# A change to a kernel

A Trainium2 kernel in raw Bass for eight cores. Each change is traced through the code before it is run; then its result is given, and at the end why.

## The inputs

From the reference program:

~~~python
D_MODEL = 1024
BATCH = 16
SEQ = 2048
DEPTH = 2
DEC_BATCH = 8
DEC_SEQ = 16
PAST_LEN = 2048
CHUNK = 64
Q_BLOCK = 128
A_HEADS = 4
A_HALF_DIM = 64
A_QK_DIM = 2 * A_HALF_DIM
A_V_DIM = 2 * A_HALF_DIM
A_WIDTH = A_HEADS * A_V_DIM
LAMBDA_INIT_0 = 0.2
N_BUCKETS = 32
MAX_DISTANCE = 128
B_GROUPS = 4
B_GROUP_DIM = 128
B_WIDTH = B_GROUPS * B_GROUP_DIM
B_CHUNK = 128
L0_SIZES = [A_HEADS * A_QK_DIM, A_HEADS * A_QK_DIM, A_WIDTH, A_WIDTH, B_WIDTH, B_WIDTH, B_WIDTH]
L0_SPLITS = [int(s) for s in np.cumsum(L0_SIZES)[:-1]]
L0_IN = int(sum(L0_SIZES))
C_WIDTH = D_MODEL
CONV_WIDTH = 31
L1_IN = 3 * C_WIDTH
RMS_EPS = 1e-6
LN_EPS = 1e-5
def setup_inputs(seed: int = 0) -> dict:
    key = jax.random.key(seed)
    ks = jax.random.split(key, 26)
    def nrm(k, shape, s):
        return jax.random.normal(k, shape, jnp.float32) * s
    return {
        "x_prompt": nrm(ks[0], (BATCH, SEQ, D_MODEL), 1.0),
        "x_sample": nrm(ks[1], (DEC_BATCH, DEC_SEQ, D_MODEL), 1.0),
        "cache_k0": nrm(ks[2], (DEC_BATCH, PAST_LEN, A_HEADS, A_QK_DIM), 1.0),
        "cache_v0": nrm(ks[3], (DEC_BATCH, PAST_LEN, A_HEADS, A_V_DIM), 1.0),
        "state_conv1": nrm(ks[4], (DEC_BATCH, CONV_WIDTH - 1, C_WIDTH), 0.5),
        "rel_bias": nrm(ks[5], (N_BUCKETS, A_HEADS), 0.5),
        "norm_g0": 1.0 + nrm(ks[6], (D_MODEL,), 0.02),
        "w_in0": nrm(ks[7], (D_MODEL, L0_IN), D_MODEL ** -0.5),
        "lambda_q1": nrm(ks[8], (A_HALF_DIM,), 0.1),
        "lambda_k1": nrm(ks[9], (A_HALF_DIM,), 0.1),
        "lambda_q2": nrm(ks[10], (A_HALF_DIM,), 0.1),
        "lambda_k2": nrm(ks[11], (A_HALF_DIM,), 0.1),
        "subln_g0": 1.0 + nrm(ks[12], (A_V_DIM,), 0.02),
        "gv_ln_g0": 1.0 + nrm(ks[13], (B_GROUPS, B_GROUP_DIM), 0.02),
        "gv_ln_b0": nrm(ks[14], (B_GROUPS, B_GROUP_DIM), 0.02),
        "w_s0": nrm(ks[15], (B_GROUPS, B_CHUNK, B_CHUNK), B_CHUNK ** -0.5),
        "b_s0": 1.0 + nrm(ks[16], (B_GROUPS, B_CHUNK), 0.1),
        "w_out0": nrm(ks[17], (A_WIDTH + B_WIDTH, D_MODEL), (A_WIDTH + B_WIDTH) ** -0.5),
        "norm_g1": 1.0 + nrm(ks[18], (D_MODEL,), 0.02),
        "w_in1": nrm(ks[19], (D_MODEL, L1_IN), D_MODEL ** -0.5),
        "w_dw1": nrm(ks[20], (CONV_WIDTH, C_WIDTH), CONV_WIDTH ** -0.5),
        "b_dw1": nrm(ks[21], (C_WIDTH,), 0.02),
        "conv_ln_g1": 1.0 + nrm(ks[22], (C_WIDTH,), 0.02),
        "conv_ln_b1": nrm(ks[23], (C_WIDTH,), 0.02),
        "w_out1": nrm(ks[24], (C_WIDTH, D_MODEL), C_WIDTH ** -0.5),
        "final_g": 1.0 + nrm(ks[25], (D_MODEL,), 0.02),
    }
~~~

## The kernel

This version passes the check below. Parts that the changes do not touch are left out, as marked.

~~~python
import math
from contextlib import ExitStack
import numpy as np
import concourse.bass as bass
import concourse.mybir as mybir
from concourse.bass_utils import run_bass_kernel_spmd
F32 = mybir.dt.float32
BF16 = mybir.dt.bfloat16
AF = mybir.ActivationFunctionType
ALU = mybir.AluOpType
AX = mybir.AxisListType
NCORES = 8
D = 1024
SEQ = 2048
NTILE = SEQ // 128
NT = 33
SAMPLE = 4
NSAMPLE = 16
NEG = -80000.0
GC = 0.7978845608028654
P_BANKS = ("pA", "pB")
S_BANKS = ("pS0", "pS1", "pM")
NPT = 5
PITCH = SEQ + 32
class Seen:
    def __init__(self, engine):
        self.engine = engine
        self.value = {}
    def wait_ge(self, sem, value):
        if value > self.value.get(id(sem), 0):
            self.value[id(sem)] = value
            self.engine.wait_ge(sem, value)
def prompt_tile(n):
    return n if n < SAMPLE else n - 1
def seq_of(n):
    return prompt_tile(n) // NTILE
def rows_of(n):
    t = prompt_tile(n) % NTILE
    return slice(t * 128, (t + 1) * 128)
def blocks_of(n):
    return 17 if n == SAMPLE else prompt_tile(n) % NTILE + 1
def width_of(n):
    return NSAMPLE if n == SAMPLE else 128
def key_slot(n, j):
    if n == SAMPLE or seq_of(n) == 0:
        return j
    return 16 if j == 0 else j - 1
def position(t):
    return t if t < SAMPLE else t + 1
def make_groups():
    groups, t = [[SAMPLE, position(0)]], 1
    for size in (4, 4, 4, 3, 4, 4, 4, 4):
        groups.append([position(k) for k in range(t, t + size)])
        t += size
    return groups
GROUPS = make_groups()
NG = len(GROUPS)
ENDS = [0, 4, NG - 1]
def tiles_of(g):
    return GROUPS[g]
def offset_of(g, i):
    return sum(width_of(n) for n in GROUPS[g][:i])
def tokens_of(g):
    return offset_of(g, len(GROUPS[g]))
def number_of(g, i):
    return sum(len(x) for x in GROUPS[:g]) + i
def segments(g):
    if g == 0:
        return [(2, 0, 0, NSAMPLE), (0, 0, NSAMPLE, 128)]
    t = prompt_tile(GROUPS[g][0])
    return [(t // NTILE, t % NTILE * 128, 0, tokens_of(g))]
def segments_upto(s):
    return sum(len(segments(k // 8)) for k in range(s % 3, s + 1, 3))
def ends_sequence(g):
    return g in ENDS
def kept_rows(g):
    return NSAMPLE if g == 0 else 30
def work_order():
    out = [("X", n, 0) for n in range(3)]
    out.extend([("A0", 0, 0), ("SETB", 0, 0), ("A0c", 0, 0), ("A0b", 0, 0), ("A0", 1, 0), ("A0c", 1, 0), ("A0b", 1, 0)])
    out.extend((k, n, 0) for k in ("K", "V", "Q") for n in range(2))
    out.extend((k, 0, 0) for k in ("G2", "SETN", "G2b", "G1", "SETW", "G2c", "SETC", "G0", "G1b", "G2d", "G3", "ZV"))
    out.append(("QK", 0, (0, 0)))
    for n in range(NT):
# ... lines 85 to 128 left out
        if n == NT - 1:
            beside = [("PREP", 0, 0), ("N1L", 0, 0), ("N1L", 0, 1), ("POST", n - 1, 3), ("FIN", n - 1, 0), ("FINb", n - 1, 0)]
            beside.extend([("CW", 0, 0), ("N1", 0, 0), ("N1L", 1, 0), ("N1", 0, 1), ("N1L", 1, 1), ("OT", n - 1, 0), ("G4", n, 0), ("G4b", n, 0)])
            beside.extend([("NB", 0, 0), ("W1B", 0, 0), ("CW", 0, 1), ("N1", 1, 0), ("N1L", 1, 2), ("NB", 0, 1), ("O", n - 1, 0), ("CW", 0, 2), ("N1", 1, 1)])
            beside.extend([("N1L", 1, 3), ("NB", 1, 0), ("O", n - 1, 1), ("CW", 0, 3), ("N1", 1, 2), ("NB", 1, 1), ("CW", 0, 4), ("N1", 1, 3), ("NB", 1, 2)])
            beside.extend([("CW", 0, 5), ("CW", 0, 6), ("CW", 0, 7), ("NB", 1, 3)])
        slots = spread(beside, n)
        nq = len(chunks(n))
        for h in range(4):
            for q in range(nq):
                out.extend(slots[h * nq + q])
                if h > 0 and q == min(1, nq - 1):
                    out.append(("POST", n, h - 1))
                if q + 1 < nq:
                    out.append(("QK", n, (h, q + 1)))
                elif h < 3:
                    out.append(("QK", n, (h + 1, 0)))
                elif n + 1 < NT:
                    out.append(("QK", n + 1, (0, 0)))
            out.append(("PV", n, h))
    last = NT - 1
    out.extend([("POST", last, 3), ("FIN", last, 0)])
    closing = {0: [("ONES", 0, 0)], 1: [("FINb", last, 0)], 3: [("OT", last, 0)], 4: [("O", last, 0), ("O", last, 1), ("WO1", 0, 0)], 6: [("PASS2", 0, 0), ("WO1", 1, 0)], 8: [("WO1", 2, 0)], 9: [("WO1", 3, 0)]}
    late = {
        4: [("P2A", 0), ("P2A", 1), ("P2C", 0)],
        5: [("P2A", 2), ("P2C", 1), ("P2B", 0), ("P2A", 3), ("P2C", 2), ("P2B", 1)],
        6: [("P2A", 4), ("P2C", 3), ("P2B", 2), ("P2A", 5), ("P2C", 4), ("P2B", 3)],
        7: [("P2A", 6), ("P2C", 5), ("P2B", 4), ("P2A", 7), ("P2C", 6), ("P2B", 5), ("XT", 0)],
        8: [("P2C", 7), ("P2B", 6), ("P2B", 7), ("XT", 1), ("TL", (0, 0)), ("TL", (0, 1)), ("XT", 2)],
        9: [("TL", (1, 0)), ("TL", (1, 1)), ("XT", 3), ("TL", (2, 0))],
        10: [("TL", (2, 1)), ("TL", (3, 0)), ("TL", (3, 1))],
    }
    steps = [(g, c) for g in range(NG) for c in range(8)]
    for s in range(len(steps) + 18):
        g, c = s // 8, s % 8
        norms, tails = [], []
        for gg, key in ((g - 1, c), (g - 2, c + 8)):
            if 0 <= gg < NG:
                for kind, x in late.get(key, []):
                    i = x[0] if kind == "TL" else x
                    if kind in ("XT", "TL") and i >= len(tiles_of(gg)):
                        continue
                    if kind == "XT":
                        out.append((kind, gg, x))
                    elif kind == "TL":
                        tails.append((kind, gg, x))
                    else:
                        norms.append((kind, gg, x))
        def tail():
            if tails:
                out.append(tails.pop(0))
                _, gg, (i, j) = out[-1]
                if j == 1:
                    out.append(("TF", gg, i))
        half = len(norms) if c == 0 else (len(norms) + 1) // 2
        if s < len(steps):
            out.extend([("PB", g, c), ("PA", g, c)])
        out.extend(closing.get(s, []))
        out.extend(norms[:half])
        if c != 7:
            tail()
        if s < len(steps):
            out.append(("PG", g, c))
            if 0 < g < NG - 1:
                if 4 <= c < 4 + len(tiles_of(g + 1)):
                    out.append(("NB", g + 1, c - 4))
                if 2 <= c < 2 + len(tiles_of(g + 1)):
                    out.append(("N1", g + 1, c - 2))
                if c < len(tiles_of(g + 1)):
                    out.append(("N1L", g + 1, c))
        out.extend(norms[half:])
        tail()
        if 3 <= s < len(steps) + 3:
            out.append(("CV", *steps[s - 3]))
        if 4 <= s < len(steps) + 4:
            out.append(("ST", *steps[s - 4]))
            if steps[s - 4][1] == 7:
                out.append(("P2S", steps[s - 4][0], 0))
        while tails:
            tail()
        if c == 7 and s < len(steps) and ends_sequence(g):
            out.extend([("TRU", g, 0), ("TRU", g, 1)])
    return out
def spread(beside, n):
    cost = dict.fromkeys(("K", "V", "Q", "G0", "G1", "G2", "G3", "O"), 28)
    cost.update({"A0b": 8, "OT": 8, "NB": 8, "G4": 4})
    total = sum(cost.get(p[0], 0) for p in beside)
    nq = len(chunks(n))
    pv = 2 * blocks_of(n)
    first = max(0, (total / 4 + pv) / nq - pv)
    share = [first if q == 0 else (total / 4 - first) / (nq - 1) for q in range(nq)] if nq > 1 else [total / 4]
    slots, room, used = [], 0, 0
    rest = list(beside)
    for k in range(4 * nq):
        room += share[k % nq]
        mine = []
        while rest and (k == 4 * nq - 1 or used + cost.get(rest[0][0], 0) / 2 <= room):
            used += cost.get(rest[0][0], 0)
            mine.append(rest.pop(0))
        slots.append(mine)
    return slots
def score_pieces():
    return [(n, h, q) for n in range(NT) for h in range(4) for q in range(len(chunks(n)))]
def count_uses(order):
    used = dict.fromkeys(("pA", "pB", "pS0", "pS1", "pM", "pO0", "pO1", "pT"), 0)
    table = {}
    turn = {"P": 0, "S": 0, "T": 0}
    def use(key, bank):
        table[key] = (bank, used[bank])
        used[bank] += 1
    for piece in order:
        kind, n, x = piece
        if kind in ("A0b", "OT", "NB", "G4"):
            use(piece, "pT")
        elif kind in ("K", "V", "Q", "G0", "G1", "G2", "G3", "O"):
# ... lines 244 to 275 left out
def halves(n, q):
    j0, j1 = chunks(n)[q]
    cut = max(j0, j1 - 256 // width_of(n))
    return [(cut, j1)] + ([(j0, cut)] if cut > j0 else [])
def chunks(n):
    nb = blocks_of(n)
    step = 512 // width_of(n)
    return [(max(0, j - step), j) for j in range(nb, 0, -step)]
def build_program():
    nc = bass.Bass("TRN2", target_bir_lowering=False)
    st = ExitStack()
    def din(name, shape, dt=F32):
        return nc.dram_tensor(name, shape, dt, kind="ExternalInput")
    def dout(name, shape):
        return nc.dram_tensor(name, shape, F32, kind="ExternalOutput")
# ... lines 291 to 329 left out
    gd_d = nc.dram_tensor("gd_scr", [4, 384], F32)
    x1_d = nc.dram_tensor("x1_scr", [33, 128, D], F32)
    u_d = nc.dram_tensor("u_scr", [3, D, PITCH], BF16)
    def sem(name):
        return st.enter_context(nc.semaphore(name))
    def ps(name, shape, dt):
        return st.enter_context(nc.psum_tensor(name, shape, dt))
    def sb(name, shape, dt):
        return st.enter_context(nc.sbuf_tensor(name, shape, dt))
    cache = ExitStack()
    KS = cache.enter_context(nc.sbuf_tensor("KS", [128, 4, 17 * 128], BF16))
    VS = cache.enter_context(nc.sbuf_tensor("VS", [128, 17, 4, 130], BF16))
    cache.close()
    setup = ExitStack()
    def sbs(name, shape):
        return setup.enter_context(nc.sbuf_tensor(name, shape, F32))
# ... lines 346 to 351 left out
    flipb = setup.enter_context(nc.sbuf_tensor("flipb", [128, 128], BF16))
    nearb = setup.enter_context(nc.sbuf_tensor("nearb", [128, 2, 4, 128], BF16))
    scb = setup.enter_context(nc.sbuf_tensor("scb", [128, 8, 31], BF16))
    zero = setup.enter_context(nc.sbuf_tensor("zero", [128, 8, 32], BF16))
# ... lines 356 to 358 left out
    cols = sb("cols", [128, 5, 8], F32)
    nhalf = sb("nhalf", [128, 8], F32)
    stt = sb("stt", [128, 64], F32)
    layer0 = ExitStack()
    def sb0(name, shape, dt):
        return layer0.enter_context(nc.sbuf_tensor(name, shape, dt))
# ... lines 365 to 367 left out
    KT = sb0("KT", [128, 4, 17 * 128], BF16)
    VA = sb0("VA", [128, 17, 4, 130], BF16)
    PT = sb0("PT", [128, NPT, 2, 512], BF16)
    BT = sb0("BT", [128, 4, 2, 128], BF16)
    BTS = sb0("BTS", [128, 4, 2, NSAMPLE], BF16)
# ... lines 373 to 375 left out
    ZU = sb0("ZU", [128, 512], BF16)
    ZVB = sb0("ZVB", [128, 512], BF16)
    SGB = sb0("SGB", [128, 512], BF16)
    SGA = sb0("SGA", [128, 2, 512], BF16)
# ... lines 380 to 383 left out
    T = sb0("T", [128, 7, 512], F32)
# ... lines 385 to 389 left out
    def sb1(name, shape, dt):
        return layer1.enter_context(nc.sbuf_tensor(name, shape, dt))
    cw = sb1("cw", [128, 8, 4, 8, 32], BF16)
    w1b = sb1("w1b", [128, 3, 8, 256], BF16)
    XN = sb1("XN", [128, 2, 8, 512], BF16)
# ... lines 395 to 406 left out
    SG = sb1("SG", [128, 2, 8, 512], BF16)
    yb = sb1("yb", [128, 2, 8, 512], BF16)
    ysq = sb1("ysq", [128, 2, 512], BF16)
    mr = sb1("mr", [128, 3, 512], F32)
    t1 = sb1("t1", [128, 3, 512], F32)
# ... lines 412 to 417 left out
    pT_ = transposes.enter_context(nc.psum_tensor("pT_", [128, 1024], BF16))
# ... lines 419 to 422 left out
    NLAM = stt[:, 5:6]
# ... lines 424 to 465 left out
    mean2, std, inv_std, centered, normed, silu, c_ready = (sem(n) for n in ("mean2", "std", "inv_std", "centered", "normed", "silu", "c_ready"))
# ... lines 467 to 469 left out
    def complete(*key):
        b, k = uses[key]
        return full[b], k + 1
    def copied(*key):
        b, k = uses[key]
        return out[b], k + 1
    def free(*key):
        b, k = uses[key]
        return out[b], k
    def x_loads(n):
        return 16 * (n // 4 + 1)
    def projections_done(at):
        at.wait_ge(*complete("G3", NT - 1, 0))
    def attention_done(at):
        projections_done(at)
        at.wait_ge(pv_done, 8 * NT)
    def layer0_done(at):
        attention_done(at)
        for slot in range(4):
            at.wait_ge(x1_kept[slot], 16 * len(range(slot, NT, 4)))
        at.wait_ge(k_kept, 16 * NT)
        at.wait_ge(v_kept, 16 * NT)
        at.wait_ge(gv_kept, 16)
    tile_at = [(g, i) for g in range(NG) for i in range(len(tiles_of(g)))]
    def step_of(g, c):
        return 8 * g + c
    def piece_before(kind, g, c, back):
        s = step_of(g, c) - back
        return (kind, s // 8, s % 8) if s >= 0 else None
    def kv_slot(kind, n):
        return (0 if kind == "K" else 1) + (5 if n == 1 else 0)
    def runs(ap):
        return ap.rearrange("p dt e -> p (dt e)").rearrange("p (a e) -> p a e", e=1024)
    def bcast_rows(t, n):
        return bass.AP(t, 0, [[0, 128], [1, n]])
    def tensor_program(pe):
        at = Seen(pe)
        def input_of(n):
            return oT if n == 1 else xnT
        def project(piece, j):
            b = uses[piece][0]
            at.wait_ge(w0_in[j], 16)
            at.wait_ge(*copied("A0b", piece[1], 0))
            at.wait_ge(*free(*piece))
            for dt in range(8):
                mm = pe.matmul(bank[b][:, :], input_of(piece[1])[:, dt, :], w0[:, j, dt, :], start=dt == 0, stop=dt == 7)
            mm.then_inc(full[b], 1)
        def transpose8(piece, source):
            at.wait_ge(*free(*piece))
            for a in range(8):
                tr = pe.transpose(pT_[:, a * 128 : (a + 1) * 128], source[:, a * 128 : (a + 1) * 128], idb[:, :])
            tr.then_inc(full["pT"], 1)
        def project_transposed(piece, j):
            b = uses[piece][0]
            at.wait_ge(w0_in[j], 16)
            at.wait_ge(*copied("A0b", piece[1], 0))
            at.wait_ge(*free(*piece))
            for h in range(4):
                for dt in range(8):
                    mm = pe.matmul(bank[b][:, h * 128 : (h + 1) * 128], w0[:, j, dt, h * 128 : (h + 1) * 128], input_of(piece[1])[:, dt, :], start=dt == 0, stop=dt == 7)
            mm.then_inc(full[b], 1)
        columns = {"V": 2, "G0": 3, "G1": 4, "G2": 5, "G3": 6}
        for piece in order:
# ... lines 533 to 624 left out
            elif kind in ("PB", "PA", "PG"):
# ... lines 626 to 628 left out
                at.wait_ge(*((w1a_in[s], 32) if x < 6 else (w1b_in[s], 16)))
                at.wait_ge(*copied("NB", n, len(tiles_of(n)) - 1))
                at.wait_ge(*free(*piece))
                for dt in range(8):
# ... lines 633 to 635 left out
            elif kind == "CV":
# ... lines 637 to 647 left out
                mm.then_inc(full[b], 1)
            elif kind == "ST":
                Tn = tokens_of(n)
                at.wait_ge(ones_ready, 1)
                at.wait_ge(*copied("CV", n, x))
                at.wait_ge(*free("ST", n, "m"))
                mm = pe.matmul(bank["pO0"][:, 0:Tn], onesb[:, :], yb[:, n % 2, x, 0:Tn], start=x == 0, stop=x == 7)
                if x == 7:
                    mm.then_inc(full["pO0"], 1)
                at.wait_ge(*free("ST", n, "s"))
                mm = pe.matmul(bank["pO1"][:, 0:Tn], onesb[:, :], ysq[:, x % 2, 0:Tn], start=x == 0, stop=x == 7)
                if x == 7:
                    mm.then_inc(full["pO1"], 1)
            elif kind == "TRU":
                n_o = kept_rows(n)
                at.wait_ge(uo_ready, 8 * (ENDS.index(n) + 1))
                at.wait_ge(idf1_in, 16)
                at.wait_ge(*free(*piece))
                for cc in range(4):
                    tr = pe.transpose(bank["pM"][0:n_o, cc * 128 : (cc + 1) * 128], uo[:, x * 4 + cc, 0:n_o], idf1[:, :])
                tr.then_inc(full["pM"], 1)
            elif kind == "TL":
                i, j = x
                w = width_of(tiles_of(n)[i])
                at.wait_ge(c_ready, 8 * n + 8)
                at.wait_ge(wo1_in[j], 32)
                at.wait_ge(*free(*piece))
                b = uses[piece][0]
                for ct in range(8):
                    mm = pe.matmul(bank[b][0:w, :], yb[:, n % 2, ct, offset_of(n, i) : offset_of(n, i) + w], wo1[:, j, ct, :], start=ct == 0, stop=ct == 7)
                mm.then_inc(full[b], 1)
    def scalar_program(act):
        at = Seen(act)
        for piece in order:
            kind, n, x = piece
            if kind == "A0":
                at.wait_ge(x_in[n % 4], x_loads(n))
# ... lines 685 to 687 left out
                at.wait_ge(o_sq, 4 * (n - 2) if n > 2 else 0)
                act.activation(out=xs[:, :], in_=xg[:, n % 4, :], func=AF.Square, accum_out=stt[:, 8 + 2 * (n % 2) : 9 + 2 * (n % 2)]).then_inc(sumsq, 1)
            elif kind in ("K", "V"):
                b = uses[piece][0]
                at.wait_ge(*complete(*piece))
                if n > 1:
                    at.wait_ge(zu_ready, n)
                act.activation(out=T[:, kv_slot(kind, n), :], in_=bank[b][:, :], func=AF.Copy).then_inc(out[b], 1)
            elif kind == "Q":
                b = uses[piece][0]
# ... lines 698 to 704 left out
            elif kind == "SETC":
                at.wait_ge(lam_prod, 4)
                act.activation(out=stt[:, 2:4], in_=stt[:, 0:2], func=AF.Exp).then_inc(lam_exp, 1)
            elif kind in ("G0", "G3"):
                b = uses[piece][0]
# ... lines 710 to 713 left out
                elif n > 0:
                    at.wait_ge(*copied("G3", n - 1, 0))
                act.activation(out=T[:, 4, :], in_=bank[b][:, :], func=AF.Tanh, scale=0.5).then_inc(gate_tanh, 1)
            elif kind in ("G1", "G2"):
                b = uses[piece][0]
# ... lines 719 to 728 left out
                act.activation(out=T[:, ta, :], in_=bank[b][:, :], func=AF.Copy)
                act.activation(out=T[:, tb_, :], in_=bank[b][:, :], func=AF.Square).then_inc(out[b], 1)
            elif kind == "G1b":
                at.wait_ge(zu_poly, n + 1)
                act.activation(out=T[:, 1, :], in_=T[:, 1, :], func=AF.Tanh, scale=GC).then_inc(zu_tanh, 1)
            elif kind == "G2b":
                at.wait_ge(gv_poly, n + 1)
                act.activation(out=T[:, 3, :], in_=T[:, 3, :], func=AF.Tanh, scale=GC).then_inc(gv_tanh, 1)
            elif kind == "QK":
                h, q = x
# ... lines 739 to 743 left out
                for k, (j0, j1) in enumerate(halves(n, q)):
                    b = uses[(*piece, k)][0]
                    e = (j1 - j0) * 2 * w
                    at.wait_ge(*complete(*piece, k))
                    act.activation(out=PT[:, p % NPT, k, 0:e], in_=bank[b][:, 0:e], func=AF.Exp, scale=0.125).then_inc(out[b], 1)
            elif kind == "FIN":
                w = width_of(n)
                at.wait_ge(o_ms, n)
                at.wait_ge(*complete("A0b", min(n + 2, NT - 1), 0))
                for h in range(4):
                    at.wait_ge(*copied("PV", n, h))
                    r = slice(h * 128, (h + 1) * 128)
                    act.activation(out=xs[0:w, r], in_=T[0:w, 5 + n % 2, r], func=AF.Square, accum_out=stt[0:w, 36 + h : 37 + h]).then_inc(o_sq, 1)
            elif kind == "N1":
                k = number_of(n, x)
                projections_done(at)
                at.wait_ge(x1_in[k % 2], 16 * (k // 2 + 1))
                if k >= 2:
                    at.wait_ge(*complete("NB", *tile_at[k - 2]))
                at.wait_ge(x1_rstd, k - 1 if k > 1 else 0)
                act.activation(out=xs1[:, k % 2, :], in_=x1n[:, k % 2, :], func=AF.Square, accum_out=stt[:, 44 + 2 * (k % 2) : 45 + 2 * (k % 2)]).then_inc(x1_sumsq, 1)
            elif kind == "PASS2":
                layer0_done(at)
            elif kind == "PB":
                Tn = tokens_of(n)
                attention_done(at)
                at.wait_ge(*complete(*piece))
                if piece_before("PA", n, x, 2):
                    at.wait_ge(*copied(*piece_before("PA", n, x, 2)))
                act.activation(out=tb[:, x % 2, 0:Tn], in_=bank["pA"][:, 0:Tn], func=AF.Tanh, scale=0.5).then_inc(out["pA"], 1)
            elif kind == "PG":
                Tn = tokens_of(n)
                at.wait_ge(*complete(*piece))
                if n >= 2:
                    at.wait_ge(c_ready, 8 * (n - 2) + x + 1)
                act.activation(out=SG[:, n % 2, x, 0:Tn], in_=bank["pS0"][:, 0:Tn], func=AF.Silu).then_inc(out["pS0"], 1)
            elif kind == "CV":
                Tn = tokens_of(n)
                at.wait_ge(*complete(*piece))
                if n >= 2:
                    at.wait_ge(*complete("TL", n - 2, (len(tiles_of(n - 2)) - 1, 1)))
                at.wait_ge(o_sq, 4 * NT)
                act.activation(out=yb[:, n % 2, x, 0:Tn], in_=bank["pS1"][:, 0:Tn], func=AF.Identity, bias=cols[:, 2, x : x + 1])
                act.activation(out=ysq[:, x % 2, 0:Tn], in_=bank["pS1"][:, 0:Tn], func=AF.Square, bias=cols[:, 2, x : x + 1]).then_inc(out["pS1"], 1)
            elif kind == "P2S":
                Tn = tokens_of(n)
                at.wait_ge(full["pO0"], n + 2)
                at.wait_ge(eps_ready, 1)
                at.wait_ge(normed, 8 * n)
                act.activation(out=mr[:, 0, 0:Tn], in_=bank["pO0"][:, 0:Tn], func=AF.Copy, scale=1.0 / 1024)
                act.activation(out=mr[:, 2, 0:Tn], in_=bank["pO0"][:, 0:Tn], func=AF.Square, scale=1.0 / 1024).then_inc(out["pO0"], 1)
                at.wait_ge(*copied("ST", n, "s"))
                act.activation(out=mr[:, 1, 0:Tn], in_=mr[:, 1, 0:Tn], func=AF.Sqrt, bias=stt[:, 56:57]).then_inc(std, 1)
            elif kind == "P2C":
                Tn = tokens_of(n)
                k = step_of(n, x)
                a = t1[:, k % 3, 0:Tn]
                at.wait_ge(normed, k + 1)
                act.activation(out=a, in_=a, func=AF.Silu, scale=cols[:, 3, x : x + 1], bias=cols[:, 4, x : x + 1]).then_inc(silu, 1)
            elif kind == "TF":
                k = number_of(n, x)
                w = width_of(tiles_of(n)[x])
                at.wait_ge(*copied("TL", n, (x, 1)))
                at.wait_ge(fin_sumsq, k)
                at.wait_ge(fin_rstd, k - 1 if k > 1 else 0)
                act.activation(out=junk1[0:w, :], in_=xt[0:w, k % 4, :], func=AF.Square, accum_out=stt[0:w, 48 + 2 * (k % 2) : 49 + 2 * (k % 2)]).then_inc(fin_sumsq, 1)
    def vector_program(dve):
        at = Seen(dve)
        at.wait_ge(idf_in, 16)
        dve.tensor_copy(idb[:, :], idf[:, :]).then_inc(idb_ready, 1)
        for piece in order:
# ... lines 815 to 818 left out
            elif kind == "A0b":
                at.wait_ge(cols_in, 16)
                at.wait_ge(*complete(*piece))
                if n > 1:
                    at.wait_ge(*complete("G3", n - 1, 0))
                dve.tensor_tensor((oT if n == 1 else xnT)[:, :, :], pT_[:, :].rearrange("p (a b) -> p a b", a=8), cols[:, 0, :].unsqueeze(2).to_broadcast([128, 8, 128]), ALU.mult).then_inc(out["pT"], 1)
            elif kind == "K":
                at.wait_ge(*copied(*piece))
# ... lines 827 to 837 left out
            elif kind == "SETB":
                at.wait_ge(rb_in, 48)
                dve.tensor_tensor(rb8[:, :], rbt[:, :], rb15[:, :], ALU.subtract).then_inc(bias_prep, 1)
                at.wait_ge(bias_prep, 1)
                dve.tensor_scalar(rb8[:, :], rb8[:, :], 8.0, None, ALU.mult).then_inc(bias_prep, 1)
# ... lines 843 to 860 left out
            elif kind == "SETC":
# ... lines 862 to 871 left out
                at.wait_ge(lam_exp, 1)
                dve.tensor_tensor(stt[:, 4:5], stt[:, 3:4], stt[:, 2:3], ALU.subtract).then_inc(lam_ready, 1)
                at.wait_ge(lam_ready, 1)
                dve.tensor_scalar(NLAM, stt[:, 4:5], -0.2, None, ALU.add).then_inc(lam_ready, 1)
# ... lines 876 to 894 left out
            elif kind == "G2c":
# ... lines 896 to 901 left out
                at.wait_ge(gv_mean2, n + 1)
                dve.scalar_tensor_tensor(stt[:, 20:24], stt[:, 20:24], 1.0 / 128, stt[:, 24:28], ALU.mult, ALU.subtract).then_inc(gv_var, 1)
            elif kind == "G2d":
                at.wait_ge(gv_rstd, n + 1)
# ... lines 906 to 920 left out
            elif kind == "POST":
# ... lines 922 to 926 left out
                if n > 0:
                    at.wait_ge(*copied("PV", n - 1, x))
                dve.reciprocal(stt[0:w, r0 : r0 + 2], bank[b][0:w, 128:259:130]).then_inc(o_recip, 1)
                at.wait_ge(o_recip, 4 * n + x + 1)
                dve.tensor_tensor(stt[0:w, r0 + 1 : r0 + 2], stt[0:w, r0 + 1 : r0 + 2], stt[0:w, 5:6], ALU.mult).then_inc(o_lam, 1)
# ... lines 932 to 958 left out
            elif kind == "N1":
                k = number_of(n, x)
                at.wait_ge(x1_rstd, k + 1)
                dve.tensor_scalar(xs1[:, k % 2, :], x1n[:, k % 2, :], stt[:, 45 + 2 * (k % 2) : 46 + 2 * (k % 2)], None, ALU.mult).then_inc(x1_scaled, 1)
            elif kind == "NB":
                w = width_of(tiles_of(n)[x])
                at.wait_ge(*complete(*piece))
                if n >= 2:
                    at.wait_ge(*complete("PG", n - 2, 7))
                dve.tensor_tensor(XN[:, n % 2, :, offset_of(n, x) : offset_of(n, x) + w], pT_[:, :].rearrange("p (a b) -> p a b", a=8)[:, :, 0:w], cols[:, 1, :].unsqueeze(2).to_broadcast([128, 8, w]), ALU.mult).then_inc(out["pT"], 1)
            elif kind == "PASS2":
                layer0_done(at)
            elif kind == "PA":
                Tn = tokens_of(n)
                s = step_of(n, x)
                at.wait_ge(*complete(*piece))
                at.wait_ge(*copied("PB", n, x))
                if ends_sequence(n):
                    n_o = kept_rows(n)
                    e = NSAMPLE if n == 0 else Tn
                    if n > 0:
                        at.wait_ge(*complete("TRU", ENDS[ENDS.index(n) - 1], 1))
                    dve.scalar_tensor_tensor(uo[:, x, 0:n_o], tb[:, x % 2, e - n_o : e], 1.0, bank["pB"][:, e - n_o : e], ALU.add, ALU.mult).then_inc(uo_ready, 1)
                if s >= 3:
                    at.wait_ge(u_kept[s % 3], 16 * segments_upto(s - 3))
                dve.scalar_tensor_tensor(u[:, s % 3, 0:Tn], tb[:, x % 2, 0:Tn], 1.0, bank["pB"][:, 0:Tn], ALU.add, ALU.mult).then_inc(out["pB"], 1)
            elif kind == "P2S":
                Tn = tokens_of(n)
                at.wait_ge(full["pO1"], n + 2)
                at.wait_ge(*copied("ST", n, "m"))
                R_ = mr[:, 1, 0:Tn]
                dve.scalar_tensor_tensor(R_, bank["pO1"][:, 0:Tn], 1.0 / 1024, mr[:, 2, 0:Tn], ALU.mult, ALU.subtract).then_inc(out["pO1"], 1)
                at.wait_ge(std, n + 1)
                dve.reciprocal(R_, R_).then_inc(inv_std, 1)
            elif kind == "P2A":
                Tn = tokens_of(n)
                k = step_of(n, x)
                a = t1[:, k % 3, 0:Tn]
                at.wait_ge(c_ready, k - 2 if k > 2 else 0)
                at.wait_ge(*copied("ST", n, "m"))
                dve.tensor_tensor(a, yb[:, n % 2, x, 0:Tn], mr[:, 0, 0:Tn], ALU.subtract).then_inc(centered, 1)
                at.wait_ge(inv_std, n + 1)
                at.wait_ge(centered, k + 1)
                dve.tensor_tensor(a, a, mr[:, 1, 0:Tn], ALU.mult).then_inc(normed, 1)
            elif kind == "P2B":
                Tn = tokens_of(n)
                k = step_of(n, x)
                at.wait_ge(silu, k + 1)
                at.wait_ge(*copied("PG", n, x))
                dve.tensor_tensor(yb[:, n % 2, x, 0:Tn], t1[:, k % 3, 0:Tn], SG[:, n % 2, x, 0:Tn], ALU.mult).then_inc(c_ready, 1)
            elif kind == "TRU":
                n_o = kept_rows(n)
                at.wait_ge(*complete(*piece))
                at.wait_ge(c1_kept, 16 * ENDS.index(n))
                dve.tensor_scalar(cst[0:n_o, x * 512 : (x + 1) * 512], bank["pM"][0:n_o, :], 0.5, None, ALU.mult).then_inc(out["pM"], 1)
            elif kind == "TL":
                i, j = x
                k = number_of(n, i)
                w = width_of(tiles_of(n)[i])
                xv = xt[0:w, k % 4, j * 512 : (j + 1) * 512]
                at.wait_ge(xt_in[k % 4], 16 * (k // 4 + 1))
                at.wait_ge(*complete(*piece))
                b = uses[piece][0]
                dve.tensor_tensor(xv, xv, bank[b][0:w, :], ALU.add).then_inc(out[b], 1)
            elif kind == "TF":
                k = number_of(n, x)
                w = width_of(tiles_of(n)[x])
                at.wait_ge(fin_rstd, k + 1)
                at.wait_ge(fgb_in, 16)
                at.wait_ge(*copied("TL", n, (x, 1)))
                c = 49 + 2 * (k % 2)
                dve.scalar_tensor_tensor(xt[0:w, k % 4, :], xt[0:w, k % 4, :], stt[0:w, c : c + 1], fgb[0:w, :], ALU.mult, ALU.mult).then_inc(y_ready, 1)
            elif kind == "ZV":
                at.wait_ge(gv_ln, n + 1)
                if n > 0:
                    at.wait_ge(*complete("G4", n - 1, 0))
                dve.tensor_copy(ZVB[:, :], T[:, 3, :]).then_inc(zv_ready, 1)
    def gpsimd_program(pool):
        at = Seen(pool)
# ... lines 1038 to 1049 left out
        for piece in order:
# ... lines 1051 to 1124 left out
            elif kind == "W1":
                at.wait_ge(pv_done, 8 * (SAMPLE + 1))
                at.wait_ge(halo_kept, 48)
                s, part = (1, 0, 2)[n // 2], slice(3 * (n % 2), 3 * (n % 2) + 3)
                pool.dma_start(out=runs(w1a[:, s, :, :])[:, part, :], in_=w1av[s, :, part, :]).then_inc(w1a_in[s], 16)
            elif kind == "PREP":
                projections_done(at)
# ... lines 1132 to 1136 left out
            elif kind == "CW":
# ... lines 1138 to 1141 left out
                op.then_inc(cw_ready, 1)
            elif kind == "N1":
                k = number_of(n, x)
                c = 44 + 2 * (k % 2)
                ss, rs = stt[:, c : c + 1], stt[:, c + 1 : c + 2]
                at.wait_ge(x1_sumsq, k + 1)
                at.wait_ge(x1_scaled, k - 1 if k > 1 else 0)
                pool.tensor_scalar(rs, ss, 1.0 / 1024, 1e-6, ALU.mult, ALU.add).then_inc(x1_ms, 1)
                at.wait_ge(x1_ms, k + 1)
                pool.tensor_tensor(rs, rs, nhalf[:, 0:1], ALU.pow).then_inc(x1_rstd, 1)
            elif kind == "WO1":
                projections_done(at)
                at.wait_ge(*complete("O", NT - 1, 1))
                j, part = n // 2, slice(2 * (n % 2), 2 * (n % 2) + 2)
                pool.dma_start(out=runs(wo1[:, j, :, :])[:, part, :], in_=wout1_d.ap()[j].rearrange("a p e -> p a e")[:, part, :]).then_inc(wo1_in[j], 16)
            elif kind == "ONES":
                attention_done(at)
                pool.memset(onesb[:, :], 1.0).then_inc(ones_ready, 1)
            elif kind == "XT":
                k = number_of(n, x)
                tile = tiles_of(n)[x]
                w = width_of(tile)
                if k >= 4:
                    at.wait_ge(y_kept[k % 4], 16 * (k // 4))
                pool.dma_start(out=xt[0:w, k % 4, :], in_=x1_d.ap()[tile, 0:w, :]).then_inc(xt_in[k % 4], 16)
            elif kind == "TF":
                k = number_of(n, x)
                w = width_of(tiles_of(n)[x])
                c = 48 + 2 * (k % 2)
                ss, rs = stt[0:w, c : c + 1], stt[0:w, c + 1 : c + 2]
# ... lines 1172 to 1176 left out
    def sync_program(sp):
        at = Seen(sp)
# ... lines 1179 to 1181 left out
        sp.dma_start(out=idf[:, :], in_=cid_d.ap()).then_inc(idf_in, 16)
        sp.dma_start(out=cols[:, :, :], in_=cols_d.ap()).then_inc(cols_in, 16)
        for n in range(2):
            sp.dma_start(out=xg[:, n, :], in_=x_d.ap()[0, rows_of(n), :]).then_inc(x_in[n], 16)
# ... lines 1186 to 1196 left out
        for piece in order:
# ... lines 1198 to 1236 left out
            elif kind == "PASS2":
                layer0_done(at)
                sp.dma_start(out=idf1[:, :], in_=cid_d.ap()).then_inc(idf1_in, 16)
                sp.dma_start(out=fgb[:, :], in_=bcast_rows(fg_d, 1024)).then_inc(fgb_in, 16)
            elif kind == "N1L":
                k = number_of(n, x)
                tile = tiles_of(n)[x]
                projections_done(at)
                at.wait_ge(x1_kept[tile % 4], x_loads(tile))
                at.wait_ge(x1_scaled, k - 1 if k > 1 else 0)
                sp.dma_start(out=x1n[:, k % 2, :], in_=x1_d.ap()[tile]).then_inc(x1_in[k % 2], 16)
            elif kind == "PA":
                s = step_of(n, x)
                at.wait_ge(*copied(*piece))
                for q, t0, c0, w in segments(n):
                    sp.dma_start(out=u_d.ap()[q, x * 128 : (x + 1) * 128, 32 + t0 : 32 + t0 + w], in_=u[:, s % 3, c0 : c0 + w]).then_inc(u_kept[s % 3], 16)
            elif kind == "PG":
                s = step_of(n, x)
                attention_done(at)
                at.wait_ge(halo_kept, 48)
                at.wait_ge(u_kept[s % 3], 16 * segments_upto(s))
                if s >= 3:
                    at.wait_ge(*complete(*piece_before("CV", n, x, 3)))
                first = 0
                for q, t0, _, w in segments(n):
                    for j in range(4):
                        sp.dma_start(
                            out=U4[32 * j : 32 * j + 32, s % 3, :, first : first + w + 28],
                            in_=bass.AP(u_d, (q * D + x * 128) * PITCH + t0 + 1 + j, [[PITCH, 32], [32 * PITCH, 4], [1, w + 28]]),
                        ).then_inc(u4_in[s % 3], 16)
                    first += w + 28
            elif kind == "TF":
                k = number_of(n, x)
                tile = tiles_of(n)[x]
                at.wait_ge(y_ready, k + 1)
                if tile == SAMPLE:
                    sp.dma_start(out=ys_d.ap(), in_=xt[0:NSAMPLE, k % 4, :]).then_inc(y_kept[k % 4], 16)
                else:
                    sp.dma_start(out=y_d.ap()[seq_of(tile), rows_of(tile), :], in_=xt[:, k % 4, :]).then_inc(y_kept[k % 4], 16)
            elif kind == "TRU" and x == 1:
                at.wait_ge(*copied("TRU", n, 0))
                at.wait_ge(*copied("TRU", n, 1))
                if n == 0:
                    sp.dma_start(out=c1s_d.ap()[14:30, :], in_=cst[0:NSAMPLE, :]).then_inc(c1_kept, 16)
# ... lines 1281 to 1287 left out
        for slot in range(4):
            at.wait_ge(y_kept[slot], 16 * len(range(slot, NT, 4)))
    block = st.enter_context(nc.Block())
    block.tensor(tensor_program)
# ... lines 1292 to 1327 left out
_PROG = {}
def kernel(x_prompt, x_sample, cache_k0, cache_v0, state_conv1, rel_bias, norm_g0, w_in0,
# ... lines 1330 to 1368 left out
    R = res.results
# ... lines 1370 to 1382 left out
~~~

## The check

Each version is built for the chip and then run in the instruction-level simulator with its race detector on. The run must end, and the outputs must be finite and agree with the reference within bounds. A version can fail by a data race, a semaphore race, a deadlock, NaN or inf, wrong values, a read of memory that it has not written, or a refusal by the build. The simulator fills memory that was never written with NaN and refuses most reads of bytes that still belong to an earlier tile.

## Change 1, to the kernel above

~~~diff
--- before.py
+++ after.py
@@ -150,7 +150,7 @@
     out.extend([("POST", last, 3), ("FIN", last, 0)])
     closing = {0: [("ONES", 0, 0)], 1: [("FINb", last, 0)], 3: [("OT", last, 0)], 4: [("O", last, 0), ("O", last, 1), ("WO1", 0, 0)], 6: [("PASS2", 0, 0), ("WO1", 1, 0)], 8: [("WO1", 2, 0)], 9: [("WO1", 3, 0)]}
     late = {
-        4: [("P2A", 0), ("P2A", 1), ("P2C", 0)],
+        4: [("P2R", 0), ("P2A", 0), ("P2A", 1), ("P2C", 0)],
         5: [("P2A", 2), ("P2C", 1), ("P2B", 0), ("P2A", 3), ("P2C", 2), ("P2B", 1)],
         6: [("P2A", 4), ("P2C", 3), ("P2B", 2), ("P2A", 5), ("P2C", 4), ("P2B", 3)],
         7: [("P2A", 6), ("P2C", 5), ("P2B", 4), ("P2A", 7), ("P2C", 6), ("P2B", 5), ("XT", 0)],
@@ -159,8 +159,17 @@
         10: [("TL", (2, 1)), ("TL", (3, 0)), ("TL", (3, 1))],
     }
     steps = [(g, c) for g in range(NG) for c in range(8)]
-    for s in range(len(steps) + 18):
-        g, c = s // 8, s % 8
+    scaled_later = []
+    def tail(tails):
+        if tails:
+            out.append(tails.pop(0))
+            _, g, (i, j) = out[-1]
+            if j == 0 and scaled_later:
+                out.append(scaled_later.pop(0))
+            if j == 1:
+                out.append(("TF", g, i))
+                scaled_later.append(("TFb", g, i))
+    for s, (g, c) in enumerate(steps):
         norms, tails = [], []
         for gg, key in ((g - 1, c), (g - 2, c + 8)):
             if 0 <= gg < NG:
@@ -174,40 +183,59 @@
                         tails.append((kind, gg, x))
                     else:
                         norms.append((kind, gg, x))
-        def tail():
-            if tails:
-                out.append(tails.pop(0))
-                _, gg, (i, j) = out[-1]
-                if j == 1:
-                    out.append(("TF", gg, i))
         half = len(norms) if c == 0 else (len(norms) + 1) // 2
-        if s < len(steps):
-            out.extend([("PB", g, c), ("PA", g, c)])
+        out.extend([("PB", g, c), ("PA", g, c)])
         out.extend(closing.get(s, []))
         out.extend(norms[:half])
         if c != 7:
-            tail()
-        if s < len(steps):
-            out.append(("PG", g, c))
-            if 0 < g < NG - 1:
-                if 4 <= c < 4 + len(tiles_of(g + 1)):
-                    out.append(("NB", g + 1, c - 4))
-                if 2 <= c < 2 + len(tiles_of(g + 1)):
-                    out.append(("N1", g + 1, c - 2))
-                if c < len(tiles_of(g + 1)):
-                    out.append(("N1L", g + 1, c))
+            tail(tails)
+        out.append(("PG", g, c))
+        if 0 < g < NG - 1:
+            if 4 <= c < 4 + len(tiles_of(g + 1)):
+                out.append(("NB", g + 1, c - 4))
+            if 2 <= c < 2 + len(tiles_of(g + 1)):
+                out.append(("N1", g + 1, c - 2))
+            if c < len(tiles_of(g + 1)):
+                out.append(("N1L", g + 1, c))
         out.extend(norms[half:])
-        tail()
-        if 3 <= s < len(steps) + 3:
+        tail(tails)
+        if s >= 3:
             out.append(("CV", *steps[s - 3]))
-        if 4 <= s < len(steps) + 4:
+        if s >= 4:
             out.append(("ST", *steps[s - 4]))
             if steps[s - 4][1] == 7:
                 out.append(("P2S", steps[s - 4][0], 0))
         while tails:
-            tail()
-        if c == 7 and s < len(steps) and ends_sequence(g):
+            tail(tails)
+        if c == 7 and ends_sequence(g) and g < NG - 1:
             out.extend([("TRU", g, 0), ("TRU", g, 1)])
+    e, p = NG - 1, NG - 2
+    out.extend([("CV", e, 5), ("ST", e, 4), ("P2C", p, 7), ("P2B", p, 6), ("P2B", p, 7), ("CV", e, 6), ("ST", e, 5), ("XT", p, 1), ("XT", p, 2), ("CV", e, 7), ("ST", e, 6)])
+    tails = [("TL", p, (i, j)) for i in range(len(tiles_of(p))) for j in range(2)]
+    tail(tails)
+    out.extend([("ST", e, 7), ("P2S", e, 0)])
+    tail(tails)
+    out.extend([("TRU", e, 0), ("XT", p, 3), ("TRU", e, 1)])
+    tail(tails)
+    for part in range(2):
+        out.append(("P2R", e, part))
+        chain = []
+        for x in range(10):
+            chain.extend([(k, e, 8 * part + x - back) for k, back in (("P2A", 0), ("P2C", 1), ("P2B", 2)) if 0 <= x - back < 8])
+        for m, piece in enumerate(chain):
+            out.append(piece)
+            if m % 3 == 2:
+                tail(tails)
+            if m % 6 == 5 and 0 <= m // 6 - 1 + 0 < 2 and part == 0:
+                out.append(("XT", e, m // 6 - 1))
+        while tails:
+            tail(tails)
+        if part == 0:
+            out.extend([("XT", e, 2), ("XT", e, 3)])
+        tails = [("TL", e, (2 * part + i, j)) for i in range(2) for j in range(2)]
+    while tails:
+        tail(tails)
+    out.extend(scaled_later)
     return out
 def spread(beside, n):
     cost = dict.fromkeys(("K", "V", "Q", "G0", "G1", "G2", "G3", "O"), 28)
@@ -493,6 +521,8 @@
     tile_at = [(g, i) for g in range(NG) for i in range(len(tiles_of(g)))]
     def step_of(g, c):
         return 8 * g + c
+    def columns(g, part):
+        return slice(256 * part, 256 * part + 256) if g == NG - 1 else slice(0, tokens_of(g))
     def piece_before(kind, g, c, back):
         s = step_of(g, c) - back
         return (kind, s // 8, s % 8) if s >= 0 else None
@@ -669,7 +699,7 @@
             elif kind == "TL":
                 i, j = x
                 w = width_of(tiles_of(n)[i])
-                at.wait_ge(c_ready, 8 * n + 8)
+                at.wait_ge(c_ready, 8 * n + (16 if n == NG - 1 and i >= 2 else 8))
                 at.wait_ge(wo1_in[j], 32)
                 at.wait_ge(*free(*piece))
                 b = uses[piece][0]
@@ -792,14 +822,18 @@
                 at.wait_ge(normed, 8 * n)
                 act.activation(out=mr[:, 0, 0:Tn], in_=bank["pO0"][:, 0:Tn], func=AF.Copy, scale=1.0 / 1024)
                 act.activation(out=mr[:, 2, 0:Tn], in_=bank["pO0"][:, 0:Tn], func=AF.Square, scale=1.0 / 1024).then_inc(out["pO0"], 1)
+                if n == NG - 1:
+                    act.activation(out=stt[:, 58:59], in_=stt[:, 56:57], func=AF.Sqrt)
                 at.wait_ge(*copied("ST", n, "s"))
                 act.activation(out=mr[:, 1, 0:Tn], in_=mr[:, 1, 0:Tn], func=AF.Sqrt, bias=stt[:, 56:57]).then_inc(std, 1)
+                if n == NG - 1:
+                    act.activation(out=stt[:, 59:60], in_=stt[:, 56:57], func=AF.Silu)
             elif kind == "P2C":
-                Tn = tokens_of(n)
+                cut = columns(n, x // 8)
                 k = step_of(n, x)
-                a = t1[:, k % 3, 0:Tn]
+                a = t1[:, k % 3, cut]
                 at.wait_ge(normed, k + 1)
-                act.activation(out=a, in_=a, func=AF.Silu, scale=cols[:, 3, x : x + 1], bias=cols[:, 4, x : x + 1]).then_inc(silu, 1)
+                act.activation(out=a, in_=a, func=AF.Silu, scale=cols[:, 3, x % 8 : x % 8 + 1], bias=cols[:, 4, x % 8 : x % 8 + 1]).then_inc(silu, 1)
             elif kind == "TF":
                 k = number_of(n, x)
                 w = width_of(tiles_of(n)[x])
@@ -988,24 +1022,27 @@
                 at.wait_ge(*copied("ST", n, "m"))
                 R_ = mr[:, 1, 0:Tn]
                 dve.scalar_tensor_tensor(R_, bank["pO1"][:, 0:Tn], 1.0 / 1024, mr[:, 2, 0:Tn], ALU.mult, ALU.subtract).then_inc(out["pO1"], 1)
+            elif kind == "P2R":
+                cut = columns(n, x)
                 at.wait_ge(std, n + 1)
-                dve.reciprocal(R_, R_).then_inc(inv_std, 1)
+                dve.reciprocal(mr[:, 1, cut], mr[:, 1, cut]).then_inc(inv_std, 1)
             elif kind == "P2A":
-                Tn = tokens_of(n)
+                cut = columns(n, x // 8)
                 k = step_of(n, x)
-                a = t1[:, k % 3, 0:Tn]
-                at.wait_ge(c_ready, k - 2 if k > 2 else 0)
-                at.wait_ge(*copied("ST", n, "m"))
-                dve.tensor_tensor(a, yb[:, n % 2, x, 0:Tn], mr[:, 0, 0:Tn], ALU.subtract).then_inc(centered, 1)
-                at.wait_ge(inv_std, n + 1)
+                a = t1[:, k % 3, cut]
+                if n < NG - 1:
+                    at.wait_ge(c_ready, k - 2 if k > 2 else 0)
+                    at.wait_ge(*copied("ST", n, "m"))
+                    dve.tensor_tensor(a, yb[:, n % 2, x % 8, cut], mr[:, 0, cut], ALU.subtract).then_inc(centered, 1)
+                at.wait_ge(inv_std, n + 1 + x // 8)
                 at.wait_ge(centered, k + 1)
-                dve.tensor_tensor(a, a, mr[:, 1, 0:Tn], ALU.mult).then_inc(normed, 1)
+                dve.tensor_tensor(a, a, mr[:, 1, cut], ALU.mult).then_inc(normed, 1)
             elif kind == "P2B":
-                Tn = tokens_of(n)
+                cut = columns(n, x // 8)
                 k = step_of(n, x)
                 at.wait_ge(silu, k + 1)
-                at.wait_ge(*copied("PG", n, x))
-                dve.tensor_tensor(yb[:, n % 2, x, 0:Tn], t1[:, k % 3, 0:Tn], SG[:, n % 2, x, 0:Tn], ALU.mult).then_inc(c_ready, 1)
+                at.wait_ge(*copied("PG", n, x % 8))
+                dve.tensor_tensor(yb[:, n % 2, x % 8, cut], t1[:, k % 3, cut], SG[:, n % 2, x % 8, cut], ALU.mult).then_inc(c_ready, 1)
             elif kind == "TRU":
                 n_o = kept_rows(n)
                 at.wait_ge(*complete(*piece))
@@ -1020,7 +1057,7 @@
                 at.wait_ge(*complete(*piece))
                 b = uses[piece][0]
                 dve.tensor_tensor(xv, xv, bank[b][0:w, :], ALU.add).then_inc(out[b], 1)
-            elif kind == "TF":
+            elif kind == "TFb":
                 k = number_of(n, x)
                 w = width_of(tiles_of(n)[x])
                 at.wait_ge(fin_rstd, k + 1)
@@ -1154,6 +1191,13 @@
                 at.wait_ge(*complete("O", NT - 1, 1))
                 j, part = n // 2, slice(2 * (n % 2), 2 * (n % 2) + 2)
                 pool.dma_start(out=runs(wo1[:, j, :, :])[:, part, :], in_=wout1_d.ap()[j].rearrange("a p e -> p a e")[:, part, :]).then_inc(wo1_in[j], 16)
+            elif kind == "P2A" and n == NG - 1:
+                cut = columns(n, x // 8)
+                k = step_of(n, x)
+                a = t1[:, k % 3, cut]
+                at.wait_ge(c_ready, k - 2 if k > 2 else 0)
+                at.wait_ge(*copied("ST", n, "m"))
+                pool.tensor_tensor(a, yb[:, n % 2, x % 8, cut], mr[:, 0, cut], ALU.subtract).then_inc(centered, 1)
             elif kind == "ONES":
                 attention_done(at)
                 pool.memset(onesb[:, :], 1.0).then_inc(ones_ready, 1)
@@ -1265,7 +1309,7 @@
                             in_=bass.AP(u_d, (q * D + x * 128) * PITCH + t0 + 1 + j, [[PITCH, 32], [32 * PITCH, 4], [1, w + 28]]),
                         ).then_inc(u4_in[s % 3], 16)
                     first += w + 28
-            elif kind == "TF":
+            elif kind == "TFb":
                 k = number_of(n, x)
                 tile = tiles_of(n)[x]
                 at.wait_ge(y_ready, k + 1)
~~~

### Trace

1. Hunks in order.
 - `late[4]` gains `("P2R", 0)`, the reciprocal of `mr[:, 1]`.
 - `tail` becomes a function of a list, and `TFb` is queued in `scaled_later`.
 - The step loop now covers only the 72 real steps. A hand-written epilogue orders groups p = 7 and e = 8 (CV, ST, TRU, XT, TL, and P2A/P2C/P2B in two parts).
 - `columns(g, part)` is new: 256-column halves for group 8.
 - PE `TL`: the `c_ready` threshold.
 - ACT `P2S`: two one-column activations into `stt[:, 58:60]`. `P2C`: halves of `t1`.
 - DVE: `P2S` is split into `P2S` and `P2R`; `P2A` loses its subtract for group 8; `P2B` works on halves; `TF` becomes `TFb`.
 - Pool: the subtract of `P2A` for group 8, incrementing `centered`.
 - SP: the output store moves from `TF` to `TFb`.

2. Names and indices. `tensor_program` has its own local dict `columns`, but its `TL` never calls the function, so the shadowing is harmless. GROUPS sizes are 2,4,4,4,3,4,4,4,4, so NG = 9. `number_of(7, 0)` = 25 and `number_of(8, 0)` = 29. Group 8 has 512 tokens, so two halves of 256 cover it. With x up to 15, `step_of(8, x)` runs 64..79.

3. CV/ST coverage. The loop ends at s = 71 with `CV` of step 68 = (8,4) and `ST` of step 67 = (8,3). The epilogue gives CV 5, ST 4, CV 6, ST 5, CV 7, ST 6, ST 7, P2S. All eight of each are present, in order. Group 7's leftovers P2C 7, P2B 6, P2B 7 and XT 1..3 also appear once each.

4. Normal groups and P2R. P2S of group gg comes at c = 3 of the following group and P2R at c = 4, before `P2A` 0. DVE `P2R` does `at.wait_ge(std, n + 1)`, and ACT increments `std` in P2S. `inv_std` counts 1 per group, so after group 7 it is 8; group 8 part 0 brings 9 and part 1 brings 10, matching `n + 1 + x // 8`.

5. Does `centered`, now raised by two engines, allow a wait to be met by the wrong increment? DVE raises it 64 times (groups 0..7). Pool's first addition is gated by `copied("ST", 8, "m")`, which ACT raises in P2S of group 8 after `at.wait_ge(normed, 64)`. `normed` 64 follows DVE's wait for `centered` 64, so the 65th increment cannot overtake. That closes the mix.

6. New operands. Pool's `tensor_tensor` reads `yb` and `mr` and writes `t1`, all SBUF tensors, so the Trainium skill's rule that GpSimd cannot touch PSUM is kept. `mr[:, 0]` is ready by the `copied("ST", ...)` wait. The `stt` columns 58 and 59 lie within its 64 columns, and their input column 56 is guarded by `eps_ready`.

7. `TFb` placement. `tail` pops one `TFb` only when it emits a TL with `j == 0`, and pushes one when `j == 1`. So `TFb` of a tile comes after the next tile's TL (·,0). The queue never holds more than one: empty at TL(0,(0,0)), then push, pop, push. The last tile of group 7, k = 28, is therefore released only by TL(8,(0,0)).

8. `XT` against `TFb` in the steady loop. `XT` k waits `y_kept[k % 4]` for `16 * (k // 4)`, the store of tile k − 4. A tight case is XT(5,3), k = 20, needing k = 16 = (4,2): its `TFb` follows TL(5,(0,0)) at key 8, while XT 3 stands at key 9. XT(1,3), k = 5, needs k = 1, released at TL(1,(0,0)) likewise. These are in order.

9. Epilogue tails by hand. There are 8 TLs for group 7.
 - First tail: TL(7,(0,0)), which pops TFb of k = 24.
 - Second: (0,1). Third: (1,0), popping k = 25.
 - Part 0's chain has 24 pieces. m = 2: (1,1). m = 5: (2,0), popping k = 26. m = 8: (2,1). m = 11: (3,0), popping k = 27. m = 14: (3,1), pushing TFb of k = 28.
 
 XT(7,3), k = 28, needs k = 24, popped at the first tail, before it. XT(8,0) at m = 11 needs k = 25, and XT(8,1) at m = 17 needs k = 26; both have been emitted.

10. After part 0: `out.extend([("XT", e, 2), ("XT", e, 3)])`. XT(8,2), k = 31, needs k = 27, emitted at m = 11. XT(8,3) is k = 32, slot 0, so Pool executes `at.wait_ge(y_kept[0], 128)`. Slot 0's stores are k = 0,4,8,12,16,20,24,28, eight of 16 each, so 128 needs the store of k = 28. With k = 24 stored the value stands at 112.

11. Where is TFb of k = 28? Still in `scaled_later`, since no `j == 0` TL has followed (3,1). The next is TL(8,(0,0)) in part 1. Part 1's chain begins P2A 8 (m = 0), P2A 9 (m = 1), P2C 8 (m = 2), and only after m = 2 does `tail(tails)` emit TL(8,(0,0)) and then TFb(7,3).

12. Can DVE reach that TFb? DVE meets P2R(8,1), then P2A(8,8), where k = 72 and it runs `at.wait_ge(centered, k + 1)`, that is 73. Increments so far: 64 from DVE plus 8 from Pool's part 0, total 72. The 73rd comes from Pool's own P2A(8,8), which stands behind XT(8,3) in Pool's order, since `for piece in order` drives the Pool stream.

13. The cycle: Pool XT(8,3) waits `y_kept[0]` ≥ 128. SP's store of k = 28 waits `y_ready` ≥ 29. DVE's TFb of k = 28 stands behind P2A(8,8), which waits `centered` ≥ 73. Pool's P2A(8,8) stands behind XT(8,3). `Seen` skips a wait only when an equal or higher value was already waited for, and neither 128 nor 73 was. No other line increments `y_kept[0]` or `centered` beyond the counts of steps 10 and 12.

14. The remaining new parts. P2B(8, x) writes columns 0..255 of `yb` in part 0, while part 1's subtract reads 256..511, which is disjoint. TL of group 8 waits 72 for tiles 0 and 1 and 80 for 2 and 3, matching the two parts. Part of the Pool and SP programs and `count_uses` is left out; the printed lines suffice for the cycle.

15. Weighing: no earlier race or refusal emerged from the printed lines. The cycle of step 13 depends only on program order and semaphore counts, so it holds on every schedule. The forecast is a run that stops near the end, with Pool waiting on `y_kept[0]` and DVE on `centered`.

Verdict before the run: it deadlocks (chance of passing: 3 in 100).

### Result

The version deadlocked.

~~~text
DeadlockException: Deadlock detected!
simulate(): machine quiescent with 5 timeline(s) still parked — deadlock:
  Core 0: DVE waits for PL, PL waits for SP, SP waits for DVE.
  Core 0: DVE is stuck at I-23349 (EventSemaphore, just before kernel.py:1039): centered (Sem240) is 72 and must be >= 73. PL I-25144 (TensorTensor, kernel.py:1200) would add 1, but comes 3 instructions after I-25141, where PL is stuck; 7 more instructions would add to it.
  Core 0: PL is stuck at I-25141 (EventSemaphore, just before kernel.py:1210): y_kept0 (Sem248) is 112 and must be >= 128. SP I-26262 (DMACopy, kernel.py:1319) would add 16, but comes 1 instruction after I-26261, where SP is stuck; 1 more instruction would add to it.
  Core 0: SP is stuck at I-26261 (EventSemaphore, just before kernel.py:1319): y_ready (Sem255) is 28 and must be >= 29. DVE I-23358 (TensorScalarPtr, kernel.py:1067) would add 1, but comes 9 instructions after I-23349, where DVE is stuck; 4 more instructions would add to it.
  Core 0: ACT is stuck at I-19204 (EventSemaphore, just before kernel.py:836): normed (Sem241) is 72 and must be >= 73. DVE I-23350 (TensorTensor, kernel.py:1039) would add 1, but comes 1 instruction after I-23349, where DVE is stuck; 7 more instructions would add to it.
  Core 0: PE is stuck at I-15343 (EventSemaphore, just before kernel.py:707): out_pM (Sem115) is 229 and must be >= 230. DVE I-23355 (TensorTensor, kernel.py:1059) would add 1, but comes 6 instructions after I-23349, where DVE is stuck; 3 more instructions would add to it.
~~~

## Trying a fix

Steps 10 to 13 found this: y_kept0 stands at 112 of 128, y_ready at 28 of 29, centered at 72 of 73. The repair can place the `TFb` of tile 28 before `("XT", e, 3)`; it already waits in `scaled_later`, so popping it there suffices.

~~~diff
--- before.py
+++ after.py
@@ -232,5 +232,5 @@
             tail(tails)
         if part == 0:
-            out.extend([("XT", e, 2), ("XT", e, 3)])
+            out.extend([("XT", e, 2), scaled_later.pop(0), ("XT", e, 3)])
         tails = [("TL", e, (2 * part + i, j)) for i in range(2) for j in range(2)]
     while tails:
~~~

After part 0, `scaled_later` holds exactly the `TFb` of tile 28, whose `TF` was emitted at m = 14. DVE then scales it before `P2R` of part 1, SP stores it, and Pool passes 128. At `TL` (8,(0,0)) the list is empty, which `tail` guards, and later pushes keep their order. The remaining epilogue waits all refer to earlier pieces. The left-out Pool lines of `TF` and a race hidden in part 1 are the remaining risk, judged small. Chance of passing: 88 in 100.

The patched version passed the check.

The pass confirms that every wait in the new order can be met and that no race shows in the simulator; the patched version was not run on a chip. It cures the fault and keeps the whole change. Pool's part 1 subtracts still stand behind `("XT", e, 3)`, as they did in the failing version; what differs is that the `TFb` of tile 28 now comes before that load in `order`. Another place to mend, not run here, would be to leave the `TFb` where it was and emit the load after the `tail` call that emits TL(8,(0,0)) and that `TFb`.

## Why change 1 failed

The rule comes from the code: each engine runs its pieces in the order of `order`, so an instruction queued behind a blocked wait can meet another wait only after the blocked one has passed. When such waits form a cycle, none of them can pass. The earlier kernel was protected twice: DVE scaled the tile in `TF`, directly after the second TL, and did the subtract itself.

A chip would hang too (not run): the cycle is made of real semaphore waits, and the Trainium skill lists unsatisfiable semaphore waits as a cause of hangs.

The trace in hindsight. Steps 10 to 13 decided it, and they hold. Step 13's "No other line increments `y_kept[0]` or `centered`" was written while parts of the Pool and SP programs were left out; the message's values and the pending increments it names agree with it. The mixing of DVE and Pool increments on `centered` (step 5) and the part thresholds 72 and 80 (step 14) stand unchanged in the patched version, whose pass settles them for the checker.

To carry over. When a change defers an instruction until a later piece triggers it, list what is still deferred at each point where another engine waits for its effect, and check that the trigger does not stand behind work that needs that waiting engine.
